# A change to a kernel

A Trainium2 kernel in raw Bass. Each change is traced through the code before it is run; then its result is given, and at the end why.

## The inputs

From the reference program:

~~~python
D_MODEL = 1024
BATCH = 1
SEQ = 512
DEPTH = 1
N_ATTN_HEADS = 8
HEAD_DIM = 64
ATTN_WIDTH = N_ATTN_HEADS * HEAD_DIM
N_CONV_GROUPS = 8
CONV_GROUP_DIM = 64
CONV_WIDTH = N_CONV_GROUPS * CONV_GROUP_DIM
CONV_KSIZE = 3
D_FF = 2816
Q_BLOCK = 128
N_SUBLAYERS = 3
N_MOD = 3
EPS = 1e-6
FFN_RES_WEIGHT = 0.5
MIX_IN_WIDTH = 3 * CONV_WIDTH + 3 * ATTN_WIDTH + 2 * D_MODEL
CHUNK = 64
PLE_DIM = 256
GMLP_GROUPS = 8
GMLP_GROUP_DIM = 128
GMLP_WIDTH = GMLP_GROUPS * GMLP_GROUP_DIM
GMLP_BLOCK = 128
FOX_HEADS = 16
FOX_HEAD_DIM = 64
FOX_WIDTH = FOX_HEADS * FOX_HEAD_DIM
CONV_WIDTH_2 = 3
N_BRANCH = 2
IN_COLS = 2 * GMLP_WIDTH + 3 * FOX_WIDTH + FOX_HEADS + N_BRANCH * D_MODEL
_drawn_inputs = setup_inputs
def setup_inputs(seed=0):
    out = dict(first_inputs(seed))
    for name, value in second_inputs(seed + 1).items():
        if name != "x":
            out[name + "_2"] = value
    return out
def setup_inputs(seed=0):
    import zlib
    import numpy as np
    out = dict(_drawn_inputs(seed))
    spreads = {}
    factors = {'norm1_g': 8.0,
     'norm2_g': 6.278,
     'b_merge': 8.0,
     'norm3_g': 45.82,
     'norm_mix_g_2': 4.313,
     'gmlp_ln_g_2': 8.0,
     'gmlp_ln_b_2': 8.0,
     'norm_ffn_g_2': 12.215,
     'conv_b_2': 12.459,
     'norm_ple_g_2': 200.0,
     'norm_final_g_2': 22.534,
     'gmlp_b_s_2': 3.014,
     'p_2': 8.0,
     'w_ple_2': 8.0,
     'w_ple_gate_2': 8.0}
    for name, (base, spread) in spreads.items():
        noise = np.random.default_rng([zlib.crc32(name.encode()), seed]).standard_normal(out[name].shape)
        drawn = base * np.exp(spread * noise) if base else spread * noise
        out[name] = __import__('jax').numpy.asarray(drawn.astype(out[name].dtype))
    for name, factor in factors.items():
        out[name] = (out[name] * factor).astype(out[name].dtype)
    return out
~~~

## The kernel

This version passes the check below. Parts that the changes do not touch are left out, as marked.

~~~python
from contextlib import ExitStack
import numpy as np
from concourse import mybir
ACT = mybir.ActivationFunctionType
ALU = mybir.AluOpType
F32 = mybir.dt.float32
F32R = mybir.dt.float32r
BF16 = mybir.dt.bfloat16
P = 128
T = 512
D = 1024
ND = D // P
NFF = 22
HALF = NFF // 2
NB = T // P
EPS = 1e-6
KB = 1024
SQRT, LOG_EXP, SILU = 3, 6, 18
N_RAW = 4
N_MORE = 14
N_SPLIT = 6
VEC = {}
NVEC = 0
# ... lines 24 to 32 left out
    def __init__(self, handle):
        self.handle = handle
        self.n = 0
    def bump(self, by):
        self.n += by
        return (self, self.n)
class Queue:
    def __init__(self, sem):
        self.sem = sem
        self.prog = []
        self.seen = {}
    def wait(self, *tokens):
        for sem, value in tokens:
            if self.seen.get(id(sem), 0) < value:
                self.seen[id(sem)] = value
                self.prog.append((None, sem.handle, value))
    def do(self, fn, sig=True):
        if not sig:
            self.prog.append((fn, None, 0))
            return None
        self.prog.append((fn, self.sem.handle, 1))
        return self.sem.bump(1)
    def dma(self, fn, sem):
        self.prog.append((fn, sem.handle, 16))
        return sem.bump(16)
    def run(self, engine):
        for fn, handle, value in self.prog:
            if fn is None:
                engine.wait_ge(handle, value)
            else:
                ins = fn(engine)
                if handle is not None:
                    ins.then_inc(handle, value)
class Tile:
    def __init__(self, name, hi, lo, tok_h, tok_l, slot):
        self.name, self.hi, self.lo = name, hi, lo
        self.tok_h, self.tok_l, self.slot = tok_h, tok_l, slot
class Pair:
    def __init__(self, hi, lo, n):
        self.hi, self.lo = hi, lo
        self.tok_h = [[None, None] for _ in range(n)]
        self.tok_l = [[None, None] for _ in range(n)]
    def set(self, k, th, tl):
        self.tok_h[k] = [th, th]
        self.tok_l[k] = [tl, tl]
MIX1 = (8, 4, 0, 14, 18, 9, 5, 1, 15, 19, 10, 6, 2, 11, 7, 3, 24, 25, 26, 27, 28, 29)
MIX2 = (4, 18, 26, 19, 27, 5, 20, 28, 21, 29, 22, 30, 0, 23, 31, 1, 2, 3, 6, 7)
FULL = slice(0, T)
HALVES = (slice(0, T // 2), slice(T // 2, T))
def block_kernel(nc, io):
    ctx = ExitStack()
    base = (nc.sbuf_base + 63) // 64 * 64
    def sb(name, shape, dt, at):
        return nc.alloc_sbuf_tensor_at(name, shape, dt, offset=base + at)
    def semaphore(name):
        return Sem(ctx.enter_context(nc.semaphore(name)))
# ... lines 89 to 96 left out
    def const(name, shape, dt):
        nonlocal cat
        n = 2 if dt == BF16 else 4
        for s in shape[1:]:
            n *= s
        t = sb(name, shape, dt, cat)
        cat += (n + 31) // 32 * 32
        return t
# ... lines 105 to 109 left out
    ident = const("ident_t", [P, P], F32)
    ident_b = const("ident_b", [P, P], BF16)
    mask_b = const("mask_b", [P, P], BF16)
    mask1_b = const("mask1_b", [P, P], BF16)
    ones = const("ones_t", [P, 1], F32)
    one_row = const("one_row", [1, P], F32)
# ... lines 116 to 129 left out
    late = cat
    negone = const("negone_t", [P, P], F32)
    negtri_r = const("negtri_r", [P, P], F32R)
    negone_r = const("negone_r", [P, P], F32R)
    cact = const("cact_t", [P, D], F32)
    arena = (cat + 63) // 64 * 64
    assert base + arena + 86 * KB <= nc.sbuf_usable_end, base + arena + 86 * KB - nc.sbuf_usable_end
    def ar(name, shape, dt, kb):
        return sb(name, shape, dt, arena + int(kb * KB))
# ... lines 139 to 170 left out
    sb_t = [ar(f"sb_t{i}", [P, 1536], F32, 56 + 6 * i) for i in range(2)]
    sp_hi = ar("sp_hi", [P, 1536], F32R, 68)
    sp_lo = ar("sp_lo", [P, 1536], F32R, 74)
    cv_v = ar("cv_v", [P, T + 2], F32, 80)
    cv_y = ar("cv_y", [P, T], F32, 82.5)
# ... lines 176 to 201 left out
    bank = [ctx.enter_context(nc.psum_tensor(f"bank{i}", [P, T], F32)) for i in range(8)]
    bank_free = [[] for _ in range(8)]
    ncs = nc.dram_tensor("ncs_scratch", [16, T], F32, kind="Internal").ap()
    ple_d = nc.dram_tensor("ple_scratch", [P, ND, T], F32, kind="Internal").ap()
    e_d = nc.dram_tensor("e_scratch", [P, ND, P], F32, kind="Internal").ap()
    sp = Queue(None)
    pe = Queue(semaphore("s_pe"))
    act = Queue(semaphore("s_act"))
    dve = Queue(semaphore("s_dve"))
    pool = Queue(semaphore("s_pool"))
    def mm(out, lhsT, rhs, start, stop, sig=False):
        return pe.do(lambda e: e.matmul(out, lhsT, rhs, start=start, stop=stop, skip_group_check=True), sig)
    def tr(out, in_, sig=False):
        return pe.do(lambda e: e.transpose(out, in_, ident[:, :]), sig)
    def actv(out, in_, func, **kw):
        return act.do(lambda e: e.activation(out, in_, func, **kw))
    def tt(out, a, b, op, q=dve):
        return q.do(lambda e: e.tensor_tensor(out, a, b, op))
    def stt(out, a, s, b, op0, op1):
        return dve.do(lambda e: e.scalar_tensor_tensor(out, a, s, b, op0, op1))
    def ts(out, a, s1, s2, op0, op1=None):
        if op1 is None:
            return dve.do(lambda e: e.tensor_scalar(out, a, s1, s2, op0=op0))
        return dve.do(lambda e: e.tensor_scalar(out, a, s1, s2, op0=op0, op1=op1))
    def recip(out, a):
        return dve.do(lambda e: e.reciprocal(out, a))
    def fill(q, ap, value):
        return q.do(lambda e: e.memset(ap, value))
    def copy(out, a):
        return dve.do(lambda e: e.tensor_copy(out, a))
    def table(i):
        act.do(lambda e: e.add_instruction(mybir.InstLoadActFuncSet(
            name=nc.get_next_instruction_name(), engine=mybir.EngineType.Activation, ins=[], outs=[],
            act_func_set_id=i)), sig=False)
    def f32(ap):
        return ap.bitcast(F32)
    def vec(name, i):
        c = VEC[name] + i
        return vecs[:, c:c + 1]
    def split_to(hi, lo, src, tok, free=(), q=dve):
        act.wait(tok, *free)
        th = actv(hi, src, ACT.Copy)
        q.wait(tok, th)
        tl = tt(lo, src, f32(hi), ALU.subtract, q)
        return th, tl
    stream = []
    raw_sem = [semaphore(f"s_raw{i}") for i in range(N_RAW + N_MORE)]
    raw_free = [[] for _ in range(N_RAW)]
    def raw_slot(i):
        if i < N_MORE:
            return raw_more[i], (raw_sem[N_RAW + i], 16), []
        i -= N_MORE
        return w_raw[i % N_RAW], (raw_sem[i % N_RAW], 16 * (i // N_RAW + 1)), raw_free[i % N_RAW]
# ... lines 255 to 258 left out
    def weight(name, src, n=1024):
        stream.append(("w", name, src, n))
    def ada(col):
        stream.append(("a", col, io["w_ada"][col], D))
    def load_next():
        i = st["load"]
        if i >= len(stream):
            return
        _, _, src, n = stream[i]
        raw, tok, free = raw_slot(i)
        sp.wait(*free)
        dst = raw[:, 0:n]
        sp.dma(lambda e: e.dma_start(dst, src), tok[0])
        st["load"] += 1
    def prep_next(q=dve):
        i = st["prep"]
        kind, name, _, n = stream[i]
        raw, tok, free = raw_slot(i)
        raw = raw[:, 0:n]
        if kind == "a":
            dve.wait(tok)
            c = VEC["b_ada"] + name
            bias, dst = vecs[:, c:c + 1], mod[:, name:name + 1]
            t = dve.do(lambda e: e.tensor_tensor_reduce(raw, raw, cact[:, :], 1.0, bias, ALU.mult, ALU.add, dst))
            mod_tok[name] = t
            free[:] = [t]
# ... lines 285 to 295 left out
    def pump():
        while st["prep"] < len(stream) and st["prep"] != st["hold"]:
            if stream[st["prep"]][0] == "w" and split_free[st["split"] % N_SPLIT] is None:
                return
            prep_next()
    def take(name):
        if st["take"] >= len(ready):
            pump()
        t = ready[st["take"]]
        st["take"] += 1
        assert t.name == name, (t.name, name)
        return t
    def release(tile, tok):
        split_free[tile.slot] = [tok]
    class Banks:
        def __init__(self, ids):
            self.ids, self.i = ids, 0
        def next(self):
            b = self.ids[self.i % len(self.ids)]
            self.i += 1
            return b
    def open_bank(b):
        pe.wait(*bank_free[b])
        bank_free[b] = None
    def one(b, piece, part, rhs, half, start, stop):
        kc, tile, col = piece
        c = FULL if half is None else HALVES[half]
        w = (tile.lo if part == 1 else tile.hi)[:, col:col + P]
        x = (rhs.lo if part == 2 else rhs.hi)[:, kc, c]
        toks = (rhs.tok_l if part == 2 else rhs.tok_h)[kc]
        pe.wait(tile.tok_l if part == 1 else tile.tok_h)
        pe.wait(*(toks if half is None else toks[half:half + 1]))
        return mm(bank[b][:, c], w, x, start, stop, sig=stop)
    def single(b, pieces, rhs, half=None, tail=0):
        open_bank(b)
        cut = len(pieces) - tail
        order = [(p, part) for part in (0, 1, 2) for p in pieces[:cut]]
        order += [(p, part) for part in (0, 1, 2) for p in pieces[cut:]]
        for j, (p, part) in enumerate(order):
            yield one(b, p, part, rhs, half, j == 0, j == len(order) - 1)
    class Outer:
        def __init__(self, outs, rhs):
            self.outs, self.rhs = outs, rhs
            for b, _ in outs:
                open_bank(b)
        def chunk(self, k, half=None):
            toks = []
            for b, pieces in self.outs:
                for part in (0, 2, 1):
                    start = k == 0 and part == 0 and half != 1
                    stop = k == len(pieces) - 1 and part == 1
                    t = one(b, pieces[k], part, self.rhs, half, start, stop)
                toks.append(t)
            self.toks = toks
    def finish(gen):
        t = None
        for t in gen:
            pass
        return t
    def chunks(tile, n=ND, col=0):
        return [(k, tile, col + P * k) for k in range(n)]
    def dense(names, rhs, banks, evac):
        for i, name in names:
            t = take(name)
            b = banks.next()
            for tok in single(b, chunks(t), rhs):
                yield
            release(t, tok)
            evac(i, b, tok)
            pump()
    def natural(names, lhs, banks, evac):
# ... lines 367 to 369 left out
        toks = [None] * NB
        for j, name in enumerate(names):
            tile = take(name)
            for x in range(2):
                k = 2 * j + x
                for i, b in enumerate(bs):
                    for part in (0, 2, 1):
                        w = (tile.lo if part == 2 else tile.hi)[:, T * x:T * (x + 1)]
                        a = (lhs.lo if part == 1 else lhs.hi)[:, k, P * i:P * (i + 1)]
                        pe.wait(tile.tok_l if part == 2 else tile.tok_h)
                        pe.wait(*(lhs.tok_l if part == 1 else lhs.tok_h)[k])
                        end = part == 1 and x == 1 and (i == NB - 1 or j == len(names) - 1)
                        t = mm(bank[b][:, :], a, w, k == 0 and part == 0, k == 2 * len(names) - 1 and part == 1,
                               sig=end)
                        if end:
                            toks[i] = t
# ... lines 386 to 392 left out
    def drain(gen):
        for _ in gen:
            pass
    def weave(main, steps, per, skip=0):
        due = float(skip)
        alive = True
        for s in [[]] + steps:
            for f in s:
                f()
            while alive and due >= 1:
                due -= 1
                try:
                    next(main)
                except StopIteration:
                    alive = False
            due += per
        drain(main)
# ... lines 410 to 412 left out
    ssq_free = [[], []]
    def stat(d, half=None, fold=False, adder=pool):
        hs = (0, 1) if half is None else (half,)
        c = FULL if half is None else HALVES[half]
        if half is None and d == ND - 2 and adder is pool:
            pump()
        act.wait(*[h_tok[d][h] for h in hs])
        for x in range(2 if fold else 1):
# ... lines 421 to 434 left out
            for h in hs:
                ssq_last[x][h] = t
                sq_free[x][s][h] = [t]
    def sums(half, fold=False):
        out = bank[6 + half]
        open_bank(6 + half)
        pe.wait(set_tok)
        group = [(ssq[0], ones, 0)]
        if fold:
            group += [(ssq[1], ones, 2), (ssq[0], eps, 2)]
        for x in range(2 if fold else 1):
            pe.wait(ssq_last[x][half])
        for i in range(2):
            c = 256 * half + P * i
            for j, (tile, w, col) in enumerate(group):
                t = mm(out[:, 256 + col + i:257 + col + i], tile[:, c:c + P], w[:, :], i == 0 and j == 0, True,
                       sig=i == 1 and j == len(group) - 1)
        for x in range(2 if fold else 1):
            ssq_free[x] = [t]
        return t
    def inverse(half, tok, fold=False):
        b = 6 + half
        c = slice(2 * half, 2 * half + 2)
# ... lines 458 to 466 left out
        return t2 if fold else t, t
    def spread(half, col, toks, start):
        b = 6 + half
        pe.wait(id_tok, *toks)
        for i in range(2):
            w = col[:, 2 * half + i:2 * half + i + 1].to_broadcast([P, P])
            t = mm(bank[b][:, P * i:P * (i + 1)], w, ident[:, :], start and i == 0, True, sig=i == 1)
        return t
    class Normed:
        def __init__(self, u, half, inv_tok, gain, shift, free):
            self.u, self.half, self.gain, self.shift = u, half, gain, shift
            self.inv_tok, self.free = inv_tok, free
            self.n = 0
        def need(self, k):
            while self.n <= min(k + 1, ND):
                if self.n < ND:
                    self.high(self.n)
                if self.n:
                    self.low(self.n - 1)
                self.n += 1
# ... lines 487 to 500 left out
        def low(self, d):
            c, s = HALVES[self.half], d % 4
            x, hi = u0[s][:, :], f32(self.u.hi[:, d, c])
            dve.wait(self.u.tok_h[d][self.half], *self.free)
            if self.shift:
                t = stt(self.u.lo[:, d, c], x, self.shift(d), hi, ALU.add, ALU.subtract)
            else:
                t = tt(self.u.lo[:, d, c], x, hi, ALU.subtract)
            self.u.tok_l[d][self.half] = t
            u0_free[s] = [t]
    u0_free = [[] for _ in range(4)]
    u_free = [[], []]
    def last_halves(last, rhs, banks, evac, fold=False):
        table(SQRT)
        for d, pieces, _ in last:
# ... lines 516 to 520 left out
        def all_second():
            for d, pieces, tiles in last:
                b = banks.next()
                for tok in single(b, pieces, rhs, 1):
                    yield
                ends.append((d, b, tok))
                for t in tiles:
                    release(t, tok)
        gen = all_second()
        total = sum(3 * len(p) for _, p, _ in last)
        def some(n):
            for _ in range(n):
                next(gen, None)
# ... lines 534 to 536 left out
        some(8)
        it = spread(0, inv2 if fold else inv, [it, all_t], False)
        drain(gen)
        return it, ends
    def boundary(last, rhs, banks, evac, gain, shift, names, fold=False):
        it, ends = last_halves(last, rhs, banks, evac, fold)
        u = Pair(u_hi, u_lo, ND)
# ... lines 544 to 557 left out
        p.chunk(3, 0)
        it = spread(1, inv2 if fold else inv, [it, all_t], False)
        for k in range(4, ND):
            a.need(k)
# ... lines 562 to 575 left out
    def swiglu(m, bg, tg, bu, tu, s):
        act.wait(tg, *s_free[s])
        t1 = actv(ff_s[s][:, :], bank[bg][:, :], ACT.Silu)
        bank_free[bg] = [t1]
        dve.wait(t1, tu, *a_free[s])
        t2 = tt(ff_a[s][:, :], ff_s[s][:, :], bank[bu][:, :], ALU.mult)
        bank_free[bu] = [t2]
        s_free[s] = [t2]
        return t2
    def conv_into(dst, b, tok, m):
        w = [vec("conv_w_2", 44 * k + m) for k in range(3)]
        act.wait(tok)
        t = actv(dst, bank[b][:, :], ACT.Identity, scale=w[2], bias=vec("conv_b_2", m))
        for k in (1, 0):
            n = 2 - k
            dve.wait(t)
            t = stt(dst[:, n:T], bank[b][:, 0:T - n], w[k], dst[:, n:T], ALU.mult, ALU.add)
        bank_free[b] = [t]
        return t
    def convglu(m, bg, tg, bu, tu, s):
        act.wait(*s_free[s])
        t1 = conv_into(ff_s[s][:, :], bg, tg, m)
        act.wait(*c_free[s])
        t2 = conv_into(ff_c[s][:, :], bu, tu, NFF + m)
        act.wait(t1)
        t1 = actv(ff_s[s][:, :], ff_s[s][:, :], ACT.Gelu_apprx_tanh)
        dve.wait(t1, t2, *a_free[s])
        t2 = tt(ff_a[s][:, :], ff_s[s][:, :], ff_c[s][:, :], ALU.mult)
        s_free[s] = c_free[s] = [t2]
        return t2
    def ffn_tiles(tag, w_gu, w_dn, first=0, between=lambda: None):
        for h in range(2):
            for m in range(HALF * h, HALF * (h + 1)):
                if m >= first:
                    weight(f"{tag}g{m}", io[w_gu][m])
                    weight(f"{tag}u{m}", io[w_gu][NFF + m])
                between()
            for d in range(ND):
                weight(f"{tag}d{h}{d}a", io[w_dn][d, h, :, 0:768], 768)
                weight(f"{tag}d{h}{d}b", io[w_dn][d, h, :, 768:1408], 640)
                between()
    def ffn(tag, u, bs, toks, banks, glue, evac, also={}):
        for h in range(2):
# ... lines 619 to 639 left out
            for d in range(ND):
                ta, tb = take(f"{tag}d{h}{d}a"), take(f"{tag}d{h}{d}b")
                pieces = [(k, ta, P * k) for k in range(6)] + [(6 + k, tb, P * k) for k in range(5)]
                if h == 1 and d == ND - 1:
                    return [(d, pieces, (ta, tb))], a
                b = banks.next()
# ... lines 646 to 652 left out
    def last_dense(names, rhs, banks, evac):
# ... lines 654 to 664 left out
        return [(6 + i, chunks(t), (t,)) for i, t in enumerate(tiles)]
    def residual(d, b, tok, half, col=None):
        c = FULL if half is None else HALVES[half]
        dve.wait(tok, *(h_tok[d] if half is None else h_tok[d][half:half + 1]))
        if col is None:
            t = tt(hres[:, d, c], bank[b][:, c], hres[:, d, c], ALU.add)
        else:
            t = stt(hres[:, d, c], bank[b][:, c], col, hres[:, d, c], ALU.mult, ALU.add)
        bank_free[b] = [t]
        for h in ((0, 1) if half is None else (half,)):
            h_tok[d][h] = t
    qk_tok = {}
    slot_free = [[], []]
    def evac_queries(c, b, tok, scale):
        s = c % 2
        act.wait(tok, *slot_free[s])
        for p in range(2):
            own = slice(64 * p, 64 * p + 64)
            t = actv(qs_t[s][p][own, :], bank[b][own, :], ACT.Copy, scale=scale)
        dve.wait(t)
        for p in range(2):
            own, other = slice(64 * p, 64 * p + 64), slice(64 - 64 * p, 128 - 64 * p)
            t = stt(qs_t[s][p][other, :], bank[b][own, :], scale, f32(qs_t[s][p][own, :]), ALU.mult, ALU.subtract)
        bank_free[b] = [t]
        qk_tok["q", c] = t
    def evac_keys(c, b, tok):
# ... lines 691 to 703 left out
        qk_tok["k", c] = t
    def score(out, c, p, queries, keys, keys_on_rows, start, stop=False, sig=False):
        s, own = c % 2, slice(64 * p, 64 * p + 64)
        pe.wait(qk_tok["q", c], qk_tok["k", c])
        q, k = qs_t[s][p][:, queries], ks_t[s][p][:, keys]
        mm(out, *((k, q) if keys_on_rows else (q, k)), start, False)
        q, k = qs_t[s][p][own, queries], kl_t[s][own, keys]
        return mm(out, *((k, q) if keys_on_rows else (q, k)), False, stop, sig=sig)
    def mod_col(s, n, d):
        return (3 * s + n) * ND + d
# ... lines 714 to 716 left out
    def some_ada():
        if ada_left:
            ada(ada_left.pop(0))
# ... lines 720 to 773 left out
    def load(q, dst, src, *waits):
        q.wait(*waits)
        s = semaphore(f"s_in{len(in_sems)}")
        in_sems.append(s)
        return q.dma(lambda e: e.dma_start(dst, src), s)
# ... lines 779 to 789 left out
    fill(dve, one_row[:, :], 1.0)
    fill(dve, negone[:, :], -1.0)
    fill(dve, eps2[:, :], EPS * EPS)
    set_tok = fill(dve, eps[:, :], EPS)
    t = fill(pool, ident[:, :], 1.0)
    pool.wait(t)
    id_tok = pool.do(lambda e: e.affine_select(ident[:, :], ident[:, :], [[-1, P]], ALU.is_equal, 0.0,
                                               base=0, channel_multiplier=1))
    pool.wait(id_tok)
    cst_tok = pool.do(lambda e: e.tensor_copy(ident_b[:, :], ident[:, :]))
    t = fill(pool, mask_b[:, :], 0.0)
    pool.wait(t)
    mask_tok = pool.do(lambda e: e.affine_select(mask_b[:, :], mask_b[:, :], [[-1, P]], ALU.is_ge, 1e30,
                                                 base=0, channel_multiplier=1))
    t = fill(pool, mask1_b[:, :], 0.0)
    pool.wait(t)
    mask1_tok = pool.do(lambda e: e.affine_select(mask1_b[:, :], mask1_b[:, :], [[1, P]], ALU.is_gt, -1e30,
                                                  base=0, channel_multiplier=-1))
    banks = Banks([0, 1, 2, 3, 4, 5])
    table(SILU)
# ... lines 810 to 817 left out
    def embed(d):
        b = banks.next()
        w = wt[d // 4]
        tok = finish(single(b, chunks(w, 2, 256 * (d % 4)), pt))
        if d % 4 == 3:
            release(w, tok)
        if d == ND - 1:
            release(tp, tok)
        return d, b, tok
    def evac_embed(q, d, b, tok):
        q.wait(tok)
        dst = ple_s[d // 4][:, d % 4, :]
        t = copy(dst, bank[b][:, :]) if q is dve else actv(dst, bank[b][:, :], ACT.Copy)
        bank_free[b] = [t]
        ple_tok.append(t)
# ... lines 833 to 843 left out
    open_bank(7)
    pe.wait(set_tok, ssq_last[0][0])
    for i in range(NB):
        t = mm(bank[7][:, i:i + 1], ssq[0][:, P * i:P * (i + 1)], ones[:, :], i == 0, True, sig=i == NB - 1)
    ssq_free[0] = [t]
    act.wait(t)
# ... lines 850 to 854 left out
    open_bank(6)
    pe.wait(id_tok, t)
    for i in range(NB):
        it = mm(bank[6][:, P * i:P * (i + 1)], inv[:, i:i + 1].to_broadcast([P, P]), ident[:, :], i == 0, True, sig=i == NB - 1)
    outs += [embed(d) for d in (5, 6, 7)]
    evac_embed(act, *outs[2])
    evac_embed(act, *outs[3])
    def gain_of(s, d):
        dst = gmul[:, ND * s + d:ND * s + d + 1]
        c = mod_col(s, 1, d)
        dve.wait(mod_tok[c])
        return stt(dst, mod[:, c:c + 1], 1.0, vec(f"norm{s + 1}_g", d), ALU.add, ALU.mult)
    def gains(s):
        for d in range(ND):
            t = gain_of(s, d)
        dve.wait(t)
        return lambda d: gmul[:, ND * s + d:ND * s + d + 1]
    def shifts(s):
        def one(d):
            c = mod_col(s, 0, d)
            act.wait(mod_tok[c])
            dve.wait(mod_tok[c])
            return mod[:, c:c + 1]
        return one
# ... lines 879 to 881 left out
    N_DVE = 3
    def first_high(d):
        tg = gain_of(0, d)
        x = u0_full[d % 2][:, :]
        dve.wait(tg, it, *uf[d % 2])
        tx = stt(x, hres[:, d, :], gmul[:, d:d + 1], bank[6][:, :], ALU.mult, ALU.mult)
        bank_free[6] = [tx]
        act.wait(tx)
        if d < N_DVE:
            return tx, actv(u_hi[:, d, :], x, ACT.Identity, bias=shifts(0)(d))
        tx = actv(x, x, ACT.Identity, bias=shifts(0)(d))
        act.wait(tx)
        return tx, actv(u_hi[:, d, :], x, ACT.Copy)
    def first_low(d, tx, th):
        x, hi = u0_full[d % 2][:, :], f32(u_hi[:, d, :])
        q = dve if d < N_DVE else pool
        q.wait(tx, th)
        if d < N_DVE:
            tl = stt(u_lo[:, d, :], x, shifts(0)(d), hi, ALU.add, ALU.subtract)
        else:
            tl = tt(u_lo[:, d, :], x, hi, ALU.subtract, pool)
        u.set(d, th, tl)
        uf[d % 2] = [tl]
    def first_group(g):
        tiles = [take("1" + x) for x in first_outs[2 * g:2 * g + 2]]
        b = [banks.next() for _ in tiles]
        bs.extend(b)
        groups.append((Outer([(i, chunks(t)) for i, t in zip(b, tiles)], u), tiles))
# ... lines 910 to 934 left out
    toks = []
# ... lines 936 to 939 left out
    def gate_half(s, x):
        c = mod_col(s, 2, 0)
        for d in range(ND):
            dve.wait(mod_tok[c + d])
        t = ts(gres[:, ND * x:ND * (x + 1)], mod[:, c:c + ND], 0.5, None, ALU.mult)
        dve.wait(t)
    def ff_evac(s, x, fold=False):
        def evac(h, d, b, tok, half=None):
            if h == 0 and d == 0:
                gate_half(s, x)
            residual(d, b, tok, half, gres[:, ND * x + d:ND * x + d + 1])
            if h == 1:
                stat(d, half, fold)
        return evac, lambda d, b, tok, half: evac(1, d, b, tok, half)
    pool.wait(*ple_tok, ahead[0])
    s_ple = semaphore("s_ple")
# ... lines 956 to 958 left out
    def constant_loads():
        ct["ws"] = load(sp, ws_s[:, :, :], io["ws"], ple_st)
        ct["lnb"] = load(sp, lnb[:, :], io["ln_b"].to_broadcast([P, D]))
        ct["bs"] = load(sp, bs_row[:, :], io["b_s"])
        ct["bf"] = load(sp, b_f[:, :], io["b_f"])
    def constant_mask():
        dve.wait(ct["ws"])
        ct["ws"] = fill(dve, ws_s[64:128, :, 0:64], 0.0)
        t = fill(pool, negtri[:, :], -1.0)
        pool.wait(t)
        t = pool.do(lambda e: e.affine_select(negtri[:, :], negtri[:, :], [[-1, P]], ALU.is_ge, 0.0,
                                              base=0, channel_multiplier=1))
        pool.wait(t, set_tok)
        for o, i in ((negtri_r, negtri), (negone_r, negone)):
            pool.do(lambda e, o=o, i=i: e.tensor_copy(o[:, :], i[:, :]))
    def constant(x):
        b = 6 + x
        open_bank(b)
        pe.wait(ct["ws"], ct["lnb"], ct["bs"], set_tok)
        for i in range(4):
            g = 4 * x + i
            o = bank[b][:, P * i:P * (i + 1)]
            mm(o, lnb[:, P * g:P * (g + 1)], ws_s[:, g, :], i == 0, False)
            t = mm(o, one_row[:, :], bs_row[:, P * g:P * (g + 1)], False, True, sig=i == 3)
        act.wait(t)
        t = actv(e_s[:, 4 * x:4 * x + 4, :], bank[b][:, :].rearrange("p (g c) -> p g c", c=P), ACT.Copy)
        bank_free[b] = [t]
        return t
    def constants():
        constant(0)
        pool.wait(constant(1))
        s_e = semaphore("s_e")
        ct["e"] = pool.dma(lambda e: e.dma_start(e_d, e_s[:, :, :]), s_e)
# ... lines 992 to 996 left out
    u, bs, toks = boundary(last, a, banks, evac_h, gains(1), shifts(1), ["m12", "m16", "m13", "m17"])
# ... lines 998 to 1001 left out
    def evac_rows(dst, toks):
        def evac(i, b, tok):
            src = bank[b][:, :].rearrange("p (g c) -> p g c", c=P)
            if i % 2 == 0:
                act.wait(tok)
                t = actv(dst(i), src, ACT.Copy)
            else:
                dve.wait(tok)
                t = copy(dst(i), src)
            toks[i] = t
            bank_free[b] = [t]
        return evac
    v_tok = [None] * NB
    drain(natural([f"mv{k}" for k in range(4)], u, Banks([b for b in range(8) if b not in bs][:4]),
                  evac_rows(lambda i: v_a[:, i, :].rearrange("p (g c) -> p g c", c=P), v_tok)))
    pad_tok = fill(dve, cv_v[:, 0:2], 0.0)
    yc = Pair(yc_hi, yc_lo, 4)
    yc_tok = [None] * 4
    cv = {"y_free": []}
    def evac_conv(i, b, tok):
        c, x = divmod(i, 3)
        if x == 0:
            act.wait(tok, *cv["y_free"])
            cv["x"] = actv(cv_v[:, 2:T + 2], bank[b][:, :], ACT.Copy)
            bank_free[b] = [cv["x"]]
        elif x == 1:
            dve.wait(tok, cv["x"], pad_tok)
            t = tt(cv_v[:, 2:T + 2], cv_v[:, 2:T + 2], bank[b][:, :], ALU.mult)
            bank_free[b] = [t]
            act.wait(t, *cv["y_free"])
            t = actv(cv_y[:, :], cv_v[:, 2:T + 2], ACT.Copy, scale=vec("conv_w", 8 + c))
            for k in (1, 0):
                dve.wait(t)
                t = stt(cv_y[:, :], cv_v[:, k:k + T], vec("conv_w", 4 * k + c), cv_y[:, :], ALU.mult, ALU.add)
            cv["y"] = t
        else:
            dve.wait(tok, cv["y"])
            t = tt(yc_f[:, c, :], cv_y[:, :], bank[b][:, :], ALU.mult)
            bank_free[b] = [t]
            yc_tok[c] = t
            cv["y_free"] = [t]
    g_tok = [None] * 16
    def evac_ga(i, b, tok):
        act.wait(tok)
        g_tok[i] = actv(ga_t[i][:, :], bank[b][:, :], ACT.Identity, bias=vec("b_merge", i))
        bank_free[b] = [g_tok[i]]
    banks = Banks([0, 1, 2, 3])
    A0, A1, A2, AO = 4, 5, 6, 7
    COL = {0: (A0, 0, 0), 1: (A1, 0, 512), 3: (A1, 384, 896), 2: (A2, 0, 1024)}
    GROUPS = ((A1, 512, 512, (1, 3)), (A2, 1024, 256, (2,)), (A0, 0, 512, (0,)))
    hd = {"t_free": [[], []], "p_free": []}
    oa = Pair(oa_hi, oa_lo, 4)
    scored = [0]
    def scores1(h):
        c, p = h // 2, h % 2
        x = sb_t[h % 2]
        z = {}
        for b, o, w, js in GROUPS:
            open_bank(b)
            for j in js:
                col = COL[j][1]
                z[b] = score(bank[b][:, col:col + T - P * j], c, p, slice(P * j, T), slice(P * j, P * (j + 1)),
                             True, j == js[0], True, sig=j == js[-1])
        if p:
            slot_free[c % 2] = [z[A0]]
            scored[0] = c + 1
        for b, o, w, js in GROUPS:
            dve.wait(z[b], *hd["t_free"][h % 2])
            z[b] = ts(x[:, o:o + w], bank[b][:, 0:w], 30.0, None, ALU.min)
        for b, o, w, js in GROUPS:
            act.wait(z[b])
            t = actv(x[:, o:o + w], x[:, o:o + w], ACT.Exp)
            act.wait(t)
            z[b] = actv(x[:, o:o + w], x[:, o:o + w], ACT.Ln, bias=ones[:, :])
        for b, o, w, js in GROUPS:
            dve.wait(z[b])
            t = tt(x[:, o:o + w], bank[b][:, 0:w], x[:, o:o + w], ALU.max)
            pool.wait(t)
            for j in js:
                y = x[:, COL[j][2]:COL[j][2] + P]
                z[j] = pool.do(lambda e, y=y: e.affine_select(y, y, [[1, P]], ALU.is_gt, 0.0, base=0,
                                                              channel_multiplier=-1))
        dve.wait(z[2], z[3])
        copy(x[:, 1280:1408], x[:, 1024:1152])
        z["s"] = tt(x[:, 1408:1536], x[:, 1152:1280], x[:, 896:1024], ALU.add)
        hd["sp"] = {}
        for o, w, toks in ((512, 512, (z[1], z[3])), (1024, 512, (z[2], z["s"])), (0, 512, (z[0],))):
            dve.wait(*toks)
            act.wait(*toks, *hd["p_free"])
            th = actv(sp_hi[:, o:o + w], x[:, o:o + w], ACT.Copy)
            dve.wait(th, *hd["p_free"])
            tl = tt(sp_lo[:, o:o + w], x[:, o:o + w], f32(sp_hi[:, o:o + w]), ALU.subtract)
            hd["sp"][o] = (th, tl)
        hd["s3"] = z[3]
    def sticks(h):
        x = sb_t[h % 2]
        pe.wait(cst_tok, mask1_tok, set_tok)
        def minus(b, to, w, o, m):
            for part in (0, 1):
                pe.wait(hd["sp"][o // 512 * 512][part])
                mm(bank[b][:, to:to + w], m[:, :], (sp_hi, sp_lo)[part][:, o:o + w], False, True)
        done = {}
        minus(A1, 0, 512, 512, negtri_r)
        minus(A1, 128, 256, 1280, negone_r)
        minus(A2, 0, 256, 1024, negtri_r)
        pe.wait(hd["s3"])
        mm(bank[A2][:, 128:256], negone[:, :], x[:, 896:1024], False, True)
        for j in (1, 3, 2):
            b, col, _ = COL[j]
            done[b] = mm(bank[b][:, col:col + P], ident_b[:, :], mask1_b[:, :], False, True, sig=j != 1)
        minus(A0, 0, 512, 0, negtri_r)
        minus(A0, 128, 384, 512, negone_r)
        minus(A0, 256, 256, 1280, negone_r)
        done[A0] = mm(bank[A0][:, 0:P], ident_b[:, :], mask1_b[:, :], False, True, sig=True)
        hd["p_free"] = [done[A0]]
        toks = {}
        for b, o, w, js in GROUPS:
            act.wait(done[b])
            t = actv(x[:, o:o + w], bank[b][:, 0:w], ACT.Exp)
            bank_free[b] = [t]
            for j in js:
                toks[j] = t
        hd["a", h] = toks
    def mix1(c):
        open_bank(AO)
        for j in range(NB):
            s, w = COL[j][2], T - P * j
            pe.wait(v_tok[j])
            for p in range(2):
                h = 2 * c + p
                pe.wait(hd["a", h][j])
                t = mm(bank[AO][64 * p:64 * p + 64, P * j:T], v_a[:, j, 64 * h:64 * h + 64], sb_t[p][:, s:s + w],
                       j == 0, j == NB - 1, sig=j == NB - 1 and p == 1)
        hd["t_free"] = [[t], [t]]
        dve.wait(t)
        oa_tok[c] = copy(oa_f[:, c, :], bank[AO][:, :])
        bank_free[AO] = [oa_tok[c]]
    oa_tok = [None] * 4
    steps = []
    STICKS_AT = 14
    for h in range(8):
        s = [[] for _ in range(20)]
        s[0].append(lambda h=h: scores1(h))
        if h and h % 2 == 0:
            s[0].insert(0, lambda h=h: mix1(h // 2 - 1))
        s[STICKS_AT].append(lambda h=h: sticks(h))
        steps += s
    steps += [[lambda: mix1(3)]]
    def evac_mix1(j, b, tok):
        if j < 12:
            evac_conv(3 * (j % 4) + 2 - j // 4, b, tok)
        elif j < 20:
            c = j % 4
            assert scored[0] > c - 2
            evac_queries(c, b, tok, 0.125) if j < 16 else evac_keys(c, b, tok)
        else:
            evac_ga(j - 24, b, tok)
    table(LOG_EXP)
    weave(dense([(j, f"m{j}") for j in MIX1], u, banks, evac_mix1), steps, len(MIX1) * 24 / len(steps))
    for c in range(4):
        yc.set(c, *split_to(yc_hi[:, c, :], yc_lo[:, c, :], yc_f[:, c, :], yc_tok[c]))
    for c in range(4):
        th, tl = split_to(oa_hi[:, c, :], oa_lo[:, c, :], oa_f[:, c, :], oa_tok[c])
        oa.set(c, th, tl)
    drain(dense([(j, f"m{j}") for j in (30, 31)], u, banks, evac_mix1))
    banks = Banks([0, 1, 2, 3, 4, 5, 6, 7])
    for i in range(8):
        act.wait(g_tok[i])
        g_tok[i] = actv(ga_t[i][:, :], ga_t[i][:, :], ACT.Sigmoid)
    def paired(names, rhs, banks, evac):
        for i, name in enumerate(names):
            t = take(name)
            for x in range(2):
                b = banks.next()
                tok = finish(single(b, chunks(t, 4, 512 * x), rhs, tail=1))
                if x:
                    release(t, tok)
                evac(2 * i + x, b, tok)
            pump()
    m_tok = [None] * ND
    def evac_ya(d, b, tok):
        dve.wait(tok, g_tok[d])
        m_tok[d] = tt(ga_t[d][:, :], bank[b][:, :], ga_t[d][:, :], ALU.mult)
        bank_free[b] = [m_tok[d]]
    y_tok = [None] * ND
    def evac_yb(d, b, tok):
        act.wait(tok)
        y_tok[d] = actv(yb_t[:, d, :], bank[b][:, :], ACT.Copy)
        bank_free[b] = [y_tok[d]]
    def merging(gate, bias, y, m, merged):
        def evac(d, b, tok):
            s = d % 2
            act.wait(tok, *gate_free[s])
            t = actv(gate[s][:, :], bank[b][:, :], ACT.Sigmoid, **bias(d))
            bank_free[b] = [t]
            dve.wait(t, y_tok[d])
            t = tt(gate[s][:, :], gate[s][:, :], y(d), ALU.mult)
            dve.wait(t, m_tok[d])
            t = tt(gate[s][:, :], gate[s][:, :], m(d), ALU.add)
            th, tl = split_to(merged.hi[:, d, :], merged.lo[:, d, :], gate[s][:, :], t)
            merged.set(d, th, tl)
            gate_free[s] = [th, tl]
# ... lines 1204 to 1216 left out
    def evac_wo(d, b, tok, half=None):
        residual(d, b, tok, half, mod[:, mod_col(1, 2, d):mod_col(1, 2, d) + 1])
        stat(d, half)
    last = last_dense([f"wo{j}" for j in range(ND)], merged, banks, evac_wo)
    u, bs, toks = boundary(last, merged, banks, evac_wo, gains(2), shifts(2), ["2g0", "2u0", "2g1", "2u1"])
    evac, evac_h = ff_evac(2, 1, fold=True)
    last, a = ffn("2", u, bs, toks, banks, swiglu, evac)
    t = tt(gfold[:, :], vecs[:, VEC["final_g"]:VEC["final_g"] + ND],
           vecs[:, VEC["norm_mix_g_2"]:VEC["norm_mix_g_2"] + ND], ALU.mult)
    dve.wait(t)
    u, bs, toks = boundary(last, a, banks, evac_h, lambda d: gfold[:, d:d + 1], None,
                           ["n16", "n24", "n17", "n25"], fold=True)
    its = []
    for h in range(2):
        open_bank(6 + h)
        its.append(spread(h, inv, [], True))
    vb_tok = [[None] * NB for _ in range(2)]
    slot_free[:] = [[], []]
# ... lines 1235 to 1237 left out
    def final(h):
        dve.wait(its[h])
        for d in range(ND):
            c = HALVES[h]
            h_tok[d][h] = stt(hres[:, d, c], hres[:, d, c], vec("final_g", d), bank[6 + h][:, 0:256],
                              ALU.mult, ALU.mult)
        bank_free[6 + h] = [h_tok[ND - 1][h]]
# ... lines 1245 to 1250 left out
    n = 0
    for part in (0, 1, 2):
        for k in range(ND):
            w = (tf.lo if part == 1 else tf.hi)[:, 16 * k:16 * k + 16]
            x = (u.lo if part == 2 else u.hi)[:, k, :]
            pe.wait(tf.tok_l if part == 1 else tf.tok_h)
            t = mm(bank[b][0:16, :], w, x, n == 0, n == 23, sig=n == 23)
            n += 1
    release(tf, t)
# ... lines 1260 to 1265 left out
    def evac_zv(x):
        def evac(i, b, tok):
            act.wait(tok)
            zv_tok[i] = actv(zv[:, 4 * x:4 * x + 4, i, :], bank[b][:, :].rearrange("p (g c) -> p g c", c=P),
                             ACT.Gelu_apprx_tanh)
            bank_free[b] = [zv_tok[i]]
            o, s = bnst[:, i, 6 * x:6 * x + 6], zv[:, 4 * x:4 * x + 4, i, :]
            dve.wait(zv_tok[i])
            t = dve.do(lambda e: e.bn_stats(o, s))
            if x:
                dve.wait(t)
                o2, s2 = bnmv[:, i, :], bnst[:, i, :]
                zv_tok[i] = dve.do(lambda e: e.bn_aggr(o2, s2))
        return evac
    ids = [rest[1:] + bs[:3], rest[:1] + bs[3:] + [6, 7]]
# ... lines 1281 to 1299 left out
    dve.wait(t)
    t = dve.do(lambda e: e.tensor_tensor_scan(f_c[:, :], ones[0:16, 0:1].to_broadcast([16, T]), f_t[:, :], 0.0,
                                              ALU.mult, ALU.subtract))
    pool.wait(t)
    s_ncs = semaphore("s_ncs")
    ncs_tok = pool.dma(lambda e: e.dma_start(ncs, f_c[:, :]), s_ncs)
    c_sem = [semaphore(f"s_cum{i}") for i in range(4)]
    fx = {"c_free": [[] for _ in range(4)], "p_free": [[], []], "t_free": [[], []]}
    cum_tok = {}
    def load_cum(h):
        s = h % 4
        pool.wait(ncs_tok, *fx["c_free"][s])
        cum_tok[h] = pool.dma(lambda e: e.dma_start(at_c[s][:, :], ncs[h:h + 1, :].to_broadcast([P, T])), c_sem[s])
    for h in range(4):
        load_cum(h)
    def value_b(x, banks):
        return natural([f"nv{x}{k}" for k in range(4)], u, banks,
                       evac_rows(lambda i: v_b[x][:, i, :].rearrange("p (g c) -> p g c", c=P), vb_tok[x]))
# ... lines 1318 to 1320 left out
    S_B, T_B, O_B = (4, 5), 6, 7
# ... lines 1322 to 1324 left out
    def fox_scores(n):
# ... lines 1326 to 1329 left out
        open_bank(b)
        pe.wait(cst_tok, mask_tok)
        score(bank[b][:, 0:w], c, p, slice(P * i, w), slice(0, w), False, True)
        t = mm(bank[b][:, w - P:w], ident_b[:, :], mask_b[:, :], False, True, sig=True)
        last = i == NB - 1 and p == 1
        if last:
            slot_free[c % 2] = [t]
        pt = at_p[p][:, 0:w]
        col = slice(n % 8, n % 8 + 1)
        mcol, rcol, icol = mneg[:, col], rsum[:, col], rinv[:, col]
        dve.wait(t, cum_tok[h], *fx["p_free"][p])
        src, cum = bank[b][:, 0:w], at_c[h % 4][:, 0:w]
        t = dve.do(lambda e: e.tensor_tensor_reduce(pt, src, cum, 1.0, 3e38, ALU.add, ALU.min, mcol))
        bank_free[b] = [t]
        if i == NB - 1:
# ... lines 1345 to 1358 left out
    def fox_turn(n):
        i, p = n % 8 // 2, n % 2
        open_bank(T_B)
        pe.wait(fx["e", n], id_tok)
        for j in range(i + 1):
            t = tr(bank[T_B][:, P * j:P * (j + 1)], at_p[p][:, P * j:P * (j + 1)], sig=j == i)
        fx["p_free"][p] = [t]
        act.wait(t, *fx["t_free"][i % 2])
        t = actv(at_pt[i % 2][p][:, 0:i + 1, :], bank[T_B][:, 0:P * (i + 1)].rearrange("p (j c) -> p j c", c=P),
                 ACT.Copy)
        bank_free[T_B] = [t]
        fx["t", n] = t
    def fox_mix(n):
# ... lines 1372 to 1375 left out
        for p in range(2):
            pe.wait(fx["t", n - 1 + p])
        for j in range(i + 1):
            pe.wait(vt[j])
            for p in range(2):
                f = P * (c % 4) + 64 * p
                t = mm(bank[O_B][64 * p:64 * p + 64, P * i:P * (i + 1)], v[:, j, f:f + 64],
                       at_pt[i % 2][p][:, j, :], i == 0 and j == 0, j == i, sig=j == i and p == 1)
        fx["t_free"][i % 2] = [t]
        if i == NB - 1:
# ... lines 1386 to 1390 left out
    for n in range(64 + 4):
# ... lines 1392 to 1394 left out
        if n < 64:
            s.append(lambda n=n: fox_scores(n))
        if n >= 5 and n % 2:
            s.append(lambda n=n: fox_mix(n - 4))
        fox_steps.append(s)
# ... lines 1400 to 1427 left out
    def evac_gate2(i, b, tok):
        act.wait(tok, *(gating_end if i >= 4 else ()))
        gate_tok[i] = actv(m2[:, i, :], bank[b][:, :], ACT.Sigmoid)
        bank_free[b] = [gate_tok[i]]
    banks8 = Banks([4, 5, 6, 7])
    gating_end = []
    def gating(g):
        b = banks8.next()
        open_bank(b)
        for i in range(NB):
            pe.wait(xh_tok[i], ws_tok)
            t = mm(bank[b][:, P * i:P * (i + 1)], zv[:, g, i, :], ws[:, g, :], i == 0, True, sig=i == NB - 1)
        s = g % 3
        dst = tmp2[s][:, :].rearrange("p (i c) -> p i c", c=P)
# ... lines 1442 to 1456 left out
    def evac_ba(d, b, tok):
        x = m2[:, d, :]
        dve.wait(tok, gate_tok[d])
        m_tok[d] = tt(x, bank[b][:, :], x, ALU.mult)
        bank_free[b] = [m_tok[d]]
# ... lines 1462 to 1465 left out
    def evac_bb(d, b, tok):
        act.wait(tok)
        y_tok[d] = actv(yb2[:, d, :], bank[b][:, :], ACT.Copy)
        bank_free[b] = [y_tok[d]]
# ... lines 1470 to 1474 left out
    def evac_xo(d, b, tok, half=None):
        residual(d, b, tok, half)
        stat(d, half)
    last = last_dense([f"xo{j}" for j in range(8)], merged, banks, evac_xo)
    u, bs, toks = boundary(last, merged, banks, evac_xo, lambda d: vec("norm_ffn_g_2", d), None,
                           ["3g0", "3u0", "3g1", "3u1"])
    def evac_ff3(h, d, b, tok, half=None):
        residual(d, b, tok, half)
        if h == 1:
            stat(d, half)
    last, a = ffn("3", u, bs, toks, banks, convglu, evac_ff3)
    ple_tok = load(sp, ple[:, :, :], ple_d, ple_st, *a.tok_h[HALF - 1], *a.tok_l[HALF - 1])
    u, bs, toks = boundary(last, a, banks, lambda d, b, tok, half: evac_ff3(1, d, b, tok, half),
                           lambda d: vec("norm_ple_g_2", d), None, ["pg0", "pg1", "pg2", "pg3"])
# ... lines 1489 to 1507 left out
    def squares():
        for x in later:
            stat(*x)
        later.clear()
# ... lines 1512 to 1528 left out
    def store(half, ds, q=dve):
        c = HALVES[half]
        for d in ds:
            if q is pool:
                pool.wait(inv_tok[half], hg_tok[d])
                t = tt(out_t[:, d, c], out_t[:, d, c], inv_s[half][:, :], ALU.mult, pool)
            else:
                dve.wait(inv_tok[half], h_tok[d][half])
                t = stt(out_t[:, d, c], hres[:, d, c], vec("norm_final_g_2", d), inv_s[half][:, :], ALU.mult, ALU.mult)
            if d % 2:
                o_tok.append(load(sp, io["out"][:, d - 1:d + 1, c], out_t[:, d - 1:d + 1, c], t))
    def inv_copy(half, it):
        dve.wait(it)
        inv_tok.append(copy(inv_s[half][:, :], bank[6 + half][:, 0:256]))
    ends = []
    for n, (d, pieces) in enumerate(last):
        b = banks.next()
        gen = single(b, pieces, u, 1)
        if n == 1:
# ... lines 1548 to 1550 left out
            for _ in range(10):
                next(gen)
            it = spread(0, inv, [it], False)
            for x in ends:
                evac_pg(*x, 1)
# ... lines 1556 to 1565 left out
    it, _ = inverse(1, sums(1))
    inv_copy(1, spread(1, inv, [it], False))
    store(1, (0, 1), pool)
    store(1, (2, 3, 4, 5, 6, 7))
    sp.wait(ncs_tok, ple_st, ct["e"], *o_tok)
    with nc.Block() as block:
        @block.sync
        def _(e):
            sp.run(e)
        @block.tensor
        def _(e):
            pe.run(e)
        @block.vector
        def _(e):
            dve.run(e)
        @block.scalar
        def _(e):
            act.run(e)
        @block.gpsimd
        def _(e):
            pool.run(e)
def _layout(i):
    def tiles(w):
        k, n = w.shape
        return w.reshape(k // P, P, n // P, P).transpose(2, 1, 0, 3).reshape(n // P, P, k)
    def wide(w):
        k, n = w.shape
        return w.reshape(k // 256, 2, P, n // 512, 512).transpose(3, 0, 2, 1, 4).reshape(n // 512, k // 256, P, 1024)
    def down(w):
        return w.reshape(2, HALF, P, ND, P).transpose(3, 0, 2, 1, 4).reshape(ND, 2, P, HALF * P)
    def grouped(w, per):
        k, n = w.shape
        return (w.reshape(k // P, P, n // P // per, per, P).transpose(2, 1, 3, 0, 4)
                .reshape(n // P // per, P, per * k))
    def cols(v):
        return v.reshape(-1, P).T
# ... lines 1602 to 1636 left out
def build(nc, shapes):
    io = {k: nc.dram_tensor(f"in_{k}_dram", s, F32, kind="ExternalInput").ap() for k, s in shapes.items()}
    io["out"] = nc.dram_tensor("out_0_dram", (P, ND, T), F32, kind="ExternalOutput").ap()
    block_kernel(nc, io)
def kernel(**inputs):
    import concourse.bacc as _bacc
    from concourse.bass_utils import run_bass_kernel_spmd as _run
    arrays = _layout({k: np.asarray(v) for k, v in inputs.items()})
    nc = _bacc.Bacc("TRN2", target_bir_lowering=False, num_devices=1)
    build(nc, {k: v.shape for k, v in arrays.items()})
    r = _run(nc, [{f"in_{k}_dram": v for k, v in arrays.items()}], core_ids=[0])
    return np.ascontiguousarray(r.results[0]["out_0_dram"].transpose(2, 1, 0)).reshape(1, T, D)
~~~

## The check

Each version is built for the chip and then run in the instruction-level simulator with its race detector on. The run must end, and the outputs must be finite and agree with the reference within bounds. A version can fail by a data race, a semaphore race, a deadlock, NaN or inf, wrong values, a read of memory that it has not written, or a refusal by the build. The simulator fills memory that was never written with NaN and refuses most reads of bytes that still belong to an earlier tile.

## Change 1, to the kernel above

~~~diff
--- before.py
+++ after.py
@@ -1096,31 +1096,31 @@
     def sticks(h):
         x = sb_t[h % 2]
         pe.wait(cst_tok, mask1_tok, set_tok)
-        def minus(b, to, w, o, m):
+        def minus(b, to, w, o, m, sig=False):
             for part in (0, 1):
                 pe.wait(hd["sp"][o // 512 * 512][part])
-                mm(bank[b][:, to:to + w], m[:, :], (sp_hi, sp_lo)[part][:, o:o + w], False, True)
+                t = mm(bank[b][:, to:to + w], m[:, :], (sp_hi, sp_lo)[part][:, o:o + w], False, True,
+                       sig=sig and part == 1)
+            return t
         done = {}
         minus(A1, 0, 512, 512, negtri_r)
-        minus(A1, 128, 256, 1280, negone_r)
-        minus(A2, 0, 256, 1024, negtri_r)
-        pe.wait(hd["s3"])
-        mm(bank[A2][:, 128:256], negone[:, :], x[:, 896:1024], False, True)
-        for j in (1, 3, 2):
-            b, col, _ = COL[j]
-            done[b] = mm(bank[b][:, col:col + P], ident_b[:, :], mask1_b[:, :], False, True, sig=j != 1)
+        done[A1] = minus(A1, 128, 256, 1280, negone_r, True)
+        minus(A2, 128, 128, 896, negone_r)
+        done[A2] = minus(A2, 0, 256, 1024, negtri_r, True)
         minus(A0, 0, 512, 0, negtri_r)
         minus(A0, 128, 384, 512, negone_r)
-        minus(A0, 256, 256, 1280, negone_r)
-        done[A0] = mm(bank[A0][:, 0:P], ident_b[:, :], mask1_b[:, :], False, True, sig=True)
+        done[A0] = minus(A0, 256, 256, 1280, negone_r, True)
         hd["p_free"] = [done[A0]]
         toks = {}
         for b, o, w, js in GROUPS:
             act.wait(done[b])
             t = actv(x[:, o:o + w], bank[b][:, 0:w], ACT.Exp)
             bank_free[b] = [t]
+            pool.wait(t)
             for j in js:
-                toks[j] = t
+                y = x[:, COL[j][2]:COL[j][2] + P]
+                toks[j] = pool.do(lambda e, y=y: e.affine_select(y, y, [[1, P]], ALU.is_gt, 0.0, base=0,
+                                                                 channel_multiplier=-1))
         hd["a", h] = toks
     def mix1(c):
         open_bank(AO)
~~~

### Trace

1. Hunk contents, all inside `sticks(h)`.
 - `minus` gains `sig` and returns its last matmul's token.
 - The four `ident_b` × `mask1_b` matmuls that added -1e30 to the diagonal blocks of banks A1=4, A2=5 and A0=4-block bank `A0` (bank 4 is A0, 5 is A1, 6 is A2) are removed.
 - The fp32 matmul `negone` × `x[:, 896:1024]` and its `pe.wait(hd["s3"])` become `minus(A2, 128, 128, 896, negone_r)`.
 - `done[...]` tokens now come from the last `minus` per bank.
 - After each Exp, Pool waits for it and runs `affine_select` on a 128-column block of `sb_t[h % 2]` per j. `toks[j]` becomes a Pool token.

2. Bank numbering in step 1 is muddled; corrected from `A0, A1, A2, AO = 4, 5, 6, 7`: A0 is bank 4, A1 is 5, A2 is 6.

3. Do the new matmul operands cover the same values? For bank A2, j=2 holds queries 256 to 511 in columns 0 to 255. Query block 3 is columns 128 to 255, and needs minus the column sums of key block 3, which `scores1` leaves in `x[:, 896:1024]`. The new call reads `sp_hi` and `sp_lo` at 896:1024, width 128. Both are written by the split `o=512, w=512`, covering 512 to 1023. The wait index is 896 // 512 * 512 = 512, so `hd["sp"][512]` parts 0 and 1 guard it. hi plus lo restores the fp32 value closely. The equation is preserved.

4. Operand legality: `negone_r` and `sp_hi`/`sp_lo` are F32R, as in the neighbouring `minus` calls. The output is 128 fp32 columns at 512 bytes into one 2 KiB bank. The `lhsT` is [128,128] and the moving operand [128,128]. That fits a matmul.

5. Is `negone_r` written before PE reads it once `pe.wait(hd["s3"])` is gone? Pool writes it in `constant_mask` with signalled `tensor_copy` calls. `z[1]` and `z[3]` are later counts of the same Pool semaphore, and ACT does `act.wait(*toks, ...)` on them before making `th`. PE waits for `th`. A count of the later value includes the earlier increments, so the constant has landed. The old A1 call also read `negone_r` ahead of the removed wait.

6. Accumulation bits: `scores1` starts each bank with `start` on `js[0]` only, and every `minus` uses start False. A1 columns 0 to 383 are written by j=1 and 384 to 511 by j=3 before any `minus`. The PSUM page of the Trainium skill says a matmul without `first_mm` adds where the bit is set, which holds for all these columns. Removing the mask matmuls removes additions only.

7. Completion of each bank. A1 receives two `minus` calls; the last, part 1, signals. A2 now receives 128:256 and then 0:256; the second's part 1 signals. A0 receives 0:512, 128:512, 256:512; the third signals. The skill's TensorE page says matmuls complete in program order, so each token covers its bank. ACT reading bank 5 while PE writes bank 6 touches different banks. No PE write to bank 5 follows `done[A1]` until `open_bank(5)` waits for `bank_free` = Exp token.

8. Does Exp overwrite x too early? For A1 it writes `x[:, 512:1024]`. Readers are DVE's `z["s"]` sum and the split of 512. `done[A1]` passed waits for `sp[512]` and, since 1280 // 512 * 512 = 1024, `sp[1024]`, the latter following DVE's copy and sum. A2 writes 1024:1280, guarded by `sp[1024]`. A0 writes 0:512, guarded by `sp[0]`. PE no longer reads x in `sticks`, so that hazard shrank.

9. `hd["p_free"] = [done[A0]]`: the last PE instruction of `sticks`, so all reads of `sp_hi` and `sp_lo` are over, including the new one at 896.

10. Pool select: `pool.wait(t)` on Exp orders write after write. Blocks are j=1 at 512:640, j=3 at 896:1024, j=2 at 1024:1152, j=0 at 0:128; all lie inside their group's range. The pattern keeps column - row > 0 and fills 0.0, the same predicate as `mask1_tok` uses to keep 0. Pool touches SBUF only, so its lack of PSUM access does not matter. Each select works on disjoint columns, so no Pool instruction depends on the previous one.

11. Consumer trips: `mix1(0)` for c=0, j=0..3 waits `hd["a", h][j]` for h=0 and 1. `toks[1]` follows the A1 Exp, covering both the selected block and the untouched 640:896. For c=3, h=6 and 7, likewise. Next `scores1(2)` writes `sb_t[0]` after `hd["t_free"][0]`, mix1's final PE token, which comes after PE waited for all eight Pool tokens. `mix1` is inserted ahead of `scores1` at even h, so that token is the fresh one. The last `steps` entry runs `mix1(3)` after `sticks(7)` at step 14 of h=7.

12. Can Pool's new wait close a cycle? Tokens passed to `wait` come from calls already emitted, and each queue executes in emission order. Pool waits on ACT Exp, ACT on PE `done`, PE on splits emitted earlier. Emission order is a valid serial order. Later Pool work is only delayed. ACT's semaphore increments come only from ACT, so no other engine's increment can meet the wait.

13. Values before the select. At masked positions, row m ≥ column t, the tri matrix keeps k ≥ m, and `scores1` zeroed `sp` where k ≥ t. The subtracted sum is therefore zero in that diagonal block, and Exp sees the raw score z. Formerly it saw z - 1e30 and gave 0. Unmasked entries have z minus at least softplus(z), hence at most about 0.
 Can raw z exceed about 88.7, the fp32 limit of exp? `scores1` clips at 30.0 before its own Exp and restores by `max`, so the code allows for large z; `sticks` has no clip. z is q·k × 0.125 over 64 dims, with `norm2_g` scaled by 6.278 entering squared, about 39 times. The projection weights' spread is not printed. A pre-scale score spread near 0.1 would give about 4 and stay safe; a spread near 1 would give about 39 and overflow. The select replaces the element by 0.0 rather than multiplying, so even an inf would not reach `mix1`, though one could be met on the way.

14. Weighing: ordering, bank use, bits, indices and mask direction all close. The riskiest new access is Pool's rewrite of the diagonal blocks between Exp and `mix1`, closed by `pool.wait(t)` and `pe.wait(hd["a", h][j])`. What stays open is overflow of unmasked Exp, a possible failure of kind E resting on unseen weight scale; its effect is discarded by the select. The forecast is a pass, with E as the main alternative.

Verdict before the run: it passes the check (chance of passing: 62 in 100).

### Result

The version produced NaN or inf.

~~~text
NonfiniteError: dt.float32@bank5_set:[[512, 128], [1, 512]]_acted has 263 nonfinite elements, 0.40130615234375%
~~~

## Trying a fix

Step 13 found it: `ACT.Exp` on bank5, A1, meets unclipped masked scores; 263 of 128 x 512 elements, 0.4013%, are nonfinite. The later `affine_select` cannot undo the check. The input must be bounded before Exp, as `scores1` does.

~~~diff
--- before.py
+++ after.py
@@ -1114,7 +1114,9 @@
         toks = {}
         for b, o, w, js in GROUPS:
-            act.wait(done[b])
-            t = actv(x[:, o:o + w], bank[b][:, 0:w], ACT.Exp)
+            dve.wait(done[b])
+            t = ts(x[:, o:o + w], bank[b][:, 0:w], 30.0, None, ALU.min)
             bank_free[b] = [t]
+            act.wait(t)
+            t = actv(x[:, o:o + w], x[:, o:o + w], ACT.Exp)
             pool.wait(t)
             for j in js:
~~~

Exp now sees at most 30 in all three banks, so it stays finite; kept entries lie near or below zero and are unchanged. `done[b]` follows the splits that read `x`, Exp waits for the clip, and Pool still waits for Exp. The bank is freed by its only reader, DVE. The added DVE wait follows emission order, so no cycle arises. A hidden second fault in the new select or the replaced matmul is the main remaining risk. Chance of passing: 88 in 100.

The patched version passed the check.

The pass confirms that bounding the input of Exp removes the nonfinite values and that the select's result is right; the patched version was not run on a chip. The patch cures the fault and keeps the new select and the `negone_r` matmul. It gives up Exp's direct read of the bank: each group in `sticks` now takes one more DVE pass and one more link between queues. The run does not show what the select does with an inf.

## Why change 1 failed

The deciding rule is that a nonfinite result of an activation fails, even where a later instruction replaces it. It comes from the check and the message. Before the change the `ident_b` × `mask1_b` matmuls protected Exp: they put about -1e30 on the masked triangle, where Exp is finite. For a chip it is unclear: the select runs before `mix1`, and whether it discards an inf cleanly is not settled by these runs.

The trace in hindsight. Step 13 had the mechanism and even put a score spread near 1 at "about 39 and overflow". Step 14 then ranked it as the alternative because "its effect is discarded by the select". That weighed only the final output, though step 13 had allowed that an inf "could be met on the way".

Two printed signs argued for large scores: the 30.0 clip in `scores1`, which guards an Exp over these same scores, and `norm2_g` at 6.278, entering twice for about 39 times. With a spread of about 39, 88.7 is little more than two spreads out, well within reach of the 16,512 masked entries in bank 5 alone.

The claim that the select replaces even an inf was assumed: only the fill argument is printed, not how the instruction combines it. The trace's ordering, bank and index steps agree with the passing run, which kept the matmuls and the select; only the read that frees each bank moved from ACT to DVE.

To carry over. When a mask added before Exp becomes a select after it, bound the raw masked scores against fp32 exp overflow near 88.7, and count an intermediate inf as a failure where the check looks at values on the way.
